# A change to a kernel

A Trainium2 kernel in raw Bass for eight cores. Each change is traced through the code before it is run; then its result is given, and at the end why.

## The inputs

From the reference program:

~~~python
D_MODEL = 1024
BATCH = 16
SEQ = 2048
DEPTH = 2
N_MIXERS = 2
N_HGRN_LAYERS = (DEPTH + N_MIXERS - 1) // N_MIXERS
N_CONV_LAYERS = DEPTH // N_MIXERS
MEM_LEN = 256
HGRN_HEADS = 8
HGRN_DIM = D_MODEL // HGRN_HEADS
HGRN_CHUNK = 64
CONV_WIDTH = 31
XATTN_HEADS = 4
XATTN_DIM = D_MODEL // XATTN_HEADS
D_FF = 2816
RMS_EPS = 1e-6
LN_EPS = 1e-5
kernel_name = "hgrn2_conformer_conv_interleaved_macaron_memxattn"
def setup_inputs(seed: int = 0) -> dict:
    key = jax.random.key(seed)
    ks = iter(jax.random.split(key, 40))
    D, F, L = D_MODEL, D_FF, DEPTH
    nA, nB = N_HGRN_LAYERS, N_CONV_LAYERS
    def w(shape, fan_in):
        return jax.random.normal(next(ks), shape, jnp.float32) * (fan_in ** -0.5)
    def gain(shape):
        return 1.0 + 0.02 * jax.random.normal(next(ks), shape, jnp.float32)
    def bias(shape):
        return 0.02 * jax.random.normal(next(ks), shape, jnp.float32)
    return {
        "x": jax.random.normal(next(ks), (BATCH, SEQ, D), jnp.float32),
        "mem": jax.random.normal(next(ks), (BATCH, MEM_LEN, D), jnp.float32),
        "ffn1_norm": gain((L, D)),
        "ffn1_w_in": w((L, D, 2 * F), D),
        "ffn1_w_out": w((L, F, D), F),
        "mix_norm": gain((L, D)),
        "hgrn_w_in": w((nA, D, 4 * D), D),
        "hgrn_head_norm": gain((nA, D)),
        "hgrn_w_out": w((nA, D, D), D),
        "hgrn_lb_logits": 0.1 * jax.random.normal(next(ks), (nA + 1, D), jnp.float32),
        "conv_w_in": w((nB, D, 2 * D), D),
        "conv_b_in": bias((nB, 2 * D)),
        "conv_dw": w((nB, CONV_WIDTH, D), CONV_WIDTH),
        "conv_dw_b": bias((nB, D)),
        "conv_ln_g": gain((nB, D)),
        "conv_ln_b": bias((nB, D)),
        "conv_w_out": w((nB, D, D), D),
        "conv_b_out": bias((nB, D)),
        "xattn_norm": gain((L, D)),
        "xattn_wq": w((L, D, D), D),
        "xattn_wkv": w((L, D, 2 * D), D),
        "xattn_wo": w((L, D, D), D),
        "ffn2_norm": gain((L, D)),
        "ffn2_w_in": w((L, D, 2 * F), D),
        "ffn2_w_out": w((L, F, D), F),
        "mem_norm": gain((D,)),
        "final_norm": gain((D,)),
    }
~~~

## The kernel

This version passes the check below. Parts that the changes do not touch are left out, as marked.

~~~python
import math
import numpy as np
import concourse.bass as bass
import concourse.mybir as mybir
from concourse.bass_utils import run_bass_kernel_spmd
F32 = mybir.dt.float32
BF16 = mybir.dt.bfloat16
AF = mybir.ActivationFunctionType
ALU = mybir.AluOpType
D = 1024
KC = 8
FF = 2816
FC = 22
MEM = 256
CW = 31
PAD = 32
N_CORES = 8
RMS_EPS = 1e-6
# ... lines 19 to 33 left out
class Meter:
# ... lines 35 to 43 left out
    def transpose(self, out, in_, identity):
        k = 4.0 if in_.dtype == F32 else 1.0
        self._set(max(60.0, k * in_.shape[0] * 0.4167 + 8), 230.0)
    def activation(self, out, in_, func, bias=0.0, scale=1.0, accum_out=None):
        p = sum(0.0 if type(a) in (int, float) else 93.0 for a in (bias, scale))
        q = 0.0 if accum_out is None else 190.0
        self._set(90 + p + q + 0.833 * cols(in_), 180.0, TABLES.get(func, 0))
    def _dve(self, n, rate, fixed=160.0):
        self._set(fixed + n * rate, 90.0)
    def tensor_tensor(self, out, in0, in1, op):
        self._dve(cols(out), 0.52 if narrow(out, in0, in1) else 1.04)
    def scalar_tensor_tensor(self, out, in0, scalar, in1, op0, op1):
        self._dve(cols(out), 1.04, 120.0 if cols(out) <= 128 else 160.0)
    def tensor_scalar(self, out, in0, scalar1, scalar2, op0, op1=None):
        two = 0.5 if onchip(out, in0) else 1.0
        self._dve(cols(out), 1.04 * two * (0.5 if narrow(out, in0) else 1.0))
    def tensor_copy(self, out, in_):
        two = 0.5 if onchip(out, in_) else 1.0
        self._dve(cols(out), 1.04 * two * (0.5 if narrow(out, in_) else 1.0))
    def reciprocal(self, out, in_):
        self._dve(cols(out), 6.25)
# ... lines 65 to 72 left out
    def dma_start(self, out, in_, allow_slow_non_contiguous=False):
        n = out.shape[0] * cols(out)
        self._set(60.0, 2000.0 + n * 4 / 230.0)
# ... lines 76 to 108 left out
class Prog:
# ... lines 110 to 114 left out
        self.place = []
        self.meter = Meter()
    def bank(self, pin=False):
        self.groups.append([])
        self.place.append(0)
        return len(self.groups) - 1
    def unpin(self, b):
        pass
    def op(self, eng, fn, reads=(), writes=(), dma=False):
        idx = len(self.ops)
        deps = set()
        for k in reads:
            w = self.last_w.get(k)
            if w is not None:
                deps.add(w)
        for k in writes:
            w = self.last_w.get(k)
            if w is not None:
                deps.add(w)
            deps.update(self.readers.get(k, ()))
        for k in reads:
            self.readers.setdefault(k, []).append(idx)
        opens = -1
        for k in writes:
            self.last_w[k] = idx
            self.readers[k] = []
        for k in set(reads) | set(writes):
            if k[0] == "ps":
                if not self.groups[k[1]]:
                    opens = k[1]
                self.groups[k[1]].append(idx)
        deps.discard(idx)
        m = self.meter
        fn(m)
        busy, late = m.busy, m.late
        if dma and eng == "pool":
            busy = 900.0
        elif eng == "pool":
            busy *= 2.0
        self.ops.append(dict(eng=eng, fn=fn, deps=deps, dma=dma, signal=False, busy=busy, late=late, table=m.table, opens=opens))
        return idx
# ... lines 156 to 159 left out
        after = [[] for _ in range(n)]
# ... lines 161 to 264 left out
    def emit(self, sems, dma_sems):
# ... lines 266 to 277 left out
        for e in ENGS:
            for o in per_eng[e]:
                if o["dma"]:
# ... lines 281 to 284 left out
                    o["sem"] = ("dma", s)
                    o["val"] = slot_cnt[s]
                elif o["signal"]:
                    cnt[e] += 1
                    o["sem"] = ("eng", e)
                    o["val"] = cnt[e]
        def semobj(s):
            return dma_sems[s[1]] if s[0] == "dma" else sems[s[1]]
        def run(eng_name, eng):
            waited = {}
            for o in per_eng[eng_name]:
                need = {}
                for d in o["deps"]:
                    p = ops[d]
                    if p["eng"] == "pe" and eng_name == "pe" and not p["dma"] and not o["dma"]:
# ... lines 300 to 303 left out
                if o["dma"] and o["prev"] > 0:
# ... lines 305 to 307 left out
                for s, v in sorted(need.items()):
                    if waited.get(s, 0) >= v:
                        continue
                    eng.wait_ge(semobj(s), v)
                    waited[s] = v
                ins = o["fn"](eng)
                if o["dma"]:
# ... lines 315 to 317 left out
            for o in per_eng[eng_name]:
                if o["dma"]:
                    s = o["sem"]
                    if waited.get(s, 0) < o["val"]:
                        eng.wait_ge(semobj(s), o["val"])
                        waited[s] = o["val"]
        return run
class ABuf:
    def __init__(self, arena, off_bytes, n, dtype):
        esz = 4 if dtype == F32 else 2
        assert off_bytes % 4 == 0
        nb = n * esz
        assert nb % 4 == 0
        self.off = off_bytes
        self.esz = esz
        self.n = n
        a = arena[:, off_bytes // 4:(off_bytes + nb) // 4]
        self.ap = a if dtype == F32 else a.bitcast(BF16)
        assert tuple(self.ap.shape) == (128, n), (self.ap.shape, n)
    def keys(self, lo=0, hi=None):
        hi = self.n if hi is None else hi
        b0 = self.off + lo * self.esz
        b1 = self.off + hi * self.esz
        return [("pg", i) for i in range(b0 // PG, (b1 - 1) // PG + 1)]
class Carver:
    def __init__(self, arena, nbytes):
        self.arena = arena
# ... lines 345 to 349 left out
    def take(self, n, dtype):
        esz = 4 if dtype == F32 else 2
        nb = (n * esz + PG - 1) // PG * PG
        assert self.off + nb <= self.nbytes, ("arena overflow", self.off, nb, self.nbytes)
        b = ABuf(self.arena, self.off, n, dtype)
        self.off += nb
        return b
def build(T=2048, NSEQ=2, stages=None, dump=None):
    NT = T // 128
    NB = T // 512
    ALL = ["ffn1_0", "mix_0", "xattn_0", "ffn2_0", "ffn1_1", "mix_1", "xattn_1", "ffn2_1", "final"]
    stages = ALL if stages is None else stages
# ... lines 362 to 364 left out
    x_d = din("x", [NSEQ, T, D])
    mem_d = din("mem", [NSEQ, MEM, D])
    ffn_norm_d = [din("ffn1_norm", [2, D]), din("ffn2_norm", [2, D])]
# ... lines 368 to 371 left out
    hg_hn_d = din("hgrn_head_norm", [1, D])
    hg_wout_d = din("hgrn_w_out", [1, D, D])
    hg_lb_d = din("hgrn_lb_logits", [2, D])
    cv_win_d = din("conv_w_in", [1, D, 2 * D])
    cv_bin_d = din("conv_b_in", [1, 2 * D])
    cv_dw_d = din("conv_dw", [1, CW, D])
    cv_dwb_d = din("conv_dw_b", [1, D])
    cv_lng_d = din("conv_ln_g", [1, D])
    cv_lnb_d = din("conv_ln_b", [1, D])
# ... lines 381 to 386 left out
    mem_norm_d = din("mem_norm", [D])
    fin_norm_d = din("final_norm", [D])
    y_d = nc.dram_tensor("y", [NSEQ, T, D], F32, kind="ExternalOutput").ap()
    dbg_d = nc.dram_tensor("dbg", [128, 8, 512], F32, kind="ExternalOutput").ap() if dump is not None else None
    HNT_B = KC * T * 2
    ARENA_B = HNT_B + 87 * 1024
    from contextlib import ExitStack
    es = ExitStack()
    with es:
        def sb(name, shape, dt):
            return es.enter_context(nc.sbuf_tensor(name, list(shape), dt))
        h = sb("h", [128, NT, D], F32)
        arena = sb("arena", [128, ARENA_B // 4], F32)
        gB = sb("gB", [128, 2, D], F32)
        hn_tok = sb("hn_tok", [128, 2, D], BF16)
        junk = sb("junk", [128, D], BF16)
        ident = sb("ident", [128, 128], BF16)
        identf = sb("identf", [128, 128], F32)
# ... lines 405 to 408 left out
        stat = sb("stat", [128, 3, 32], F32)
        vecs = sb("vecs", [128, 16, 8], F32)
        dwT = sb("dwT", [128, KC, CW], F32)
        memnT = sb("memnT", [128, KC, MEM], BF16)
        eg = sb("eg", [128, 3, 4], F32)
        ps = es.enter_context(nc.psum_tensor("ps", [128, 8, 512], F32))
# ... lines 415 to 417 left out
        P = Prog()
        CV = Carver(arena, ARENA_B)
        CV.base = HNT_B
        hnT_buf = ABuf(arena, 0, KC * T, BF16)
        hnT = hnT_buf.ap.rearrange("p (c t) -> p c t", t=T)
        memt_buf = ABuf(arena, ARENA_B - 8192, 2 * D, F32)
        memt = memt_buf.ap.rearrange("p (t d) -> p t d", d=D)
        dwtok_buf = ABuf(arena, ARENA_B - 8192 - 4096, D, F32)
        dwtok = dwtok_buf.ap[0:CW, :]
        V_LB, V_OML, V_NOML, V_HN, V_BA, V_BG, V_DWB, V_LNG, V_LNB, V_L0, V_L1, V_BT, V_NH, V_LC = range(14)
        def psk(b):
            return [("ps", b)]
        def psb(b):
# ... lines 431 to 439 stand in the diff
        P.op("pool", lambda e: e.memset(onesf[:], 1.0), writes=["onesf"])
        P.op("pool", lambda e: e.tensor_copy(out=ones[:], in_=onesf[:]), reads=["onesf"], writes=["ones"])
        P.op("pool", lambda e: e.affine_select(out=onesf[:], in_=onesf[:], pattern=[[1, 128]], compare_op=ALU.is_ge, fill=0.0, base=0, channel_multiplier=-1), reads=["onesf"], writes=["onesf"])
        P.op("pool", lambda e: e.tensor_copy(out=maskT[:], in_=onesf[:]), reads=["onesf"], writes=["maskT"])
        P.op("pool", lambda e: e.memset(rmask[:], 1.0), writes=["rmask"])
# ... lines 445 to 469 stand in the diff
        def norm_stats(src_tile_ap, col, rkeys):
            P.op("act", lambda e: e.activation(out=junk[:], in_=src_tile_ap, func=AF.Square, accum_out=stat[:, 0, col:col + 1]), reads=rkeys, writes=[("ss", col), "junk"])
        def norm_rstd(n):
            P.op("act", lambda e: e.activation(out=stat[:, 1, 0:n], in_=stat[:, 0, 0:n], func=AF.Sqrt, bias=RMS_EPS, scale=1.0 / D), reads=[("ss", c) for c in range(n)], writes=["sd"])
            P.op("dve", lambda e: e.reciprocal(out=stat[:, 2, 0:n], in_=stat[:, 1, 0:n]), reads=["sd"], writes=["rstd"])
        def begin_norm(gain_src):
            g = gslot[0] % 2
            gslot[0] += 1
            load_gain(g, gain_src)
            return g
        def block_rstd(blk):
            c0 = blk * 4
            for tt in range(c0, c0 + 4):
                norm_stats(h[:, tt, :], tt, [("h", tt)])
            P.op("act", lambda e: e.activation(out=stat[:, 1, c0:c0 + 4], in_=stat[:, 0, c0:c0 + 4], func=AF.Sqrt, bias=RMS_EPS, scale=1.0 / D), reads=[("ss", c) for c in range(c0, c0 + 4)], writes=[("sd", blk)])
            P.op("dve", lambda e: e.reciprocal(out=stat[:, 2, c0:c0 + 4], in_=stat[:, 1, c0:c0 + 4]), reads=[("sd", blk)], writes=[("rstd", blk)])
        def norm_block(blk, g, skip_rstd=False):
            if not skip_rstd:
                block_rstd(blk)
            for tt in range(blk * 4, blk * 4 + 4):
                s = tt % 2
                P.op("dve", lambda e, tt=tt, s=s: e.scalar_tensor_tensor(out=hn_tok[:, s, :], in0=h[:, tt, :], scalar=stat[:, 2, tt:tt + 1], in1=gB[:, g, :], op0=ALU.mult, op1=ALU.mult),
                     reads=[("h", tt), ("rstd", blk), ("gB", g)], writes=[("hn_tok", s)])
                b = P.bank()
                for c in range(KC):
                    P.op("pe", lambda e, c=c, s=s, b=b: e.transpose(out=psb16(b)[:, c * 128:(c + 1) * 128], in_=hn_tok[:, s, c * 128:(c + 1) * 128], identity=ident[:]),
                         reads=[("hn_tok", s), "ident"], writes=psk(b))
                eng = "act" if tt % 2 == 0 else "dve"
                if eng == "act":
                    fn = lambda e, tt=tt, b=b: e.activation(out=hnT[:, :, tt * 128:(tt + 1) * 128], in_=psb16(b).rearrange("p (c t) -> p c t", t=128), func=AF.Copy)
# ... lines 500 to 515 stand in the diff
            return hk_cache[blk]
        hk_cache = {}
        def wload(dst_ap, src_ap, wkeys):
            P.op("pool", lambda e: e.dma_start(out=dst_ap, in_=src_ap), writes=wkeys, dma=True)
# ... lines 520 to 526 stand in the diff
            NS = 3
            wi = [CV.take(KC * 512, BF16) for _ in range(NS)]
            wo = [CV.take(2 * D, BF16) for _ in range(NS)]
            sg = [CV.take(512, BF16) for _ in range(2)]
            act = [CV.take(2 * 512, BF16) for _ in range(3)]
            NG = FC // 2
            def load_group(g):
                s = g % NS
                wiv = wi[s].ap.rearrange("p (a k n) -> p a k n", a=2, n=256)
                f0 = g * 256
                wload(wiv[:, 0], win[:, f0:f0 + 256].rearrange("(k p) n -> p k n", p=128), wi[s].keys(0, KC * 256))
# ... lines 538 to 543 stand in the diff
            def gateup(g, blk, a):
                s = g % NS
                wiv = wi[s].ap.rearrange("p (a k n) -> p a k n", a=2, n=256)
                actv = act[a].ap.rearrange("p (j n) -> p j n", n=512)
                for j in range(2):
                    bg = P.bank()
                    bu = P.bank()
                    for (bb, ga) in ((bg, 0), (bu, 1)):
                        for k in range(KC):
                            P.op("pe", lambda e, bb=bb, ga=ga, k=k, j=j: e.matmul(psb(bb), lhsT=wiv[:, ga, k, j * 128:(j + 1) * 128], rhs=hnT[:, k, blk * 512:(blk + 1) * 512], start=(k == 0), stop=(k == KC - 1)),
                                 reads=wi[s].keys(ga * KC * 256, (ga + 1) * KC * 256) + hnT_keys(blk), writes=psk(bb))
                    P.op("act", lambda e, bg=bg, j=j: e.activation(out=sg[j].ap, in_=psb(bg), func=AF.Silu), reads=psk(bg), writes=sg[j].keys())
                    P.op("dve", lambda e, bu=bu, j=j: e.tensor_tensor(out=actv[:, j, :], in0=psb(bu), in1=sg[j].ap, op=ALU.mult),
                         reads=psk(bu) + sg[j].keys(), writes=act[a].keys(j * 512, (j + 1) * 512))
            def outproj(g, blk, a):
                s = g % NS
                wov = wo[s].ap.rearrange("p (j n) -> p j n", n=D)
                actv = act[a].ap.rearrange("p (j n) -> p j n", n=512)
                for t4 in range(4):
                    tt = blk * 4 + t4
                    for half in range(2):
                        bo = P.bank()
                        for j in range(2):
                            P.op("pe", lambda e, bo=bo, j=j, t4=t4, half=half: e.matmul(psb(bo), lhsT=actv[:, j, t4 * 128:(t4 + 1) * 128], rhs=wov[:, j, half * 512:(half + 1) * 512], start=(j == 0), stop=(j == 1)),
# ... lines 568 to 585 stand in the diff
            wq_d = xa_wq_d[layer]
            wkv_d = xa_wkv_d[layer]
            wo_d = xa_wo_d[layer]
            CV.reset()
            wq = CV.take(KC * D, BF16)
            wo = CV.take(KC * D, BF16)
            wkv = [CV.take(KC * 512, BF16) for _ in range(2)]
            kT = CV.take(KC * MEM, BF16)
            vsb = CV.take(2 * D, BF16)
# ... lines 595 to 610 left out
            for i in range(4):
                wv = wkv[i % 2].ap.rearrange("p (k n) -> p k n", n=512)
                if i < 2:
                    for c4 in range(4):
                        b = P.bank()
                        for k in range(KC):
                            P.op("pe", lambda e, b=b, k=k, c4=c4, wv=wv: e.matmul(ps[:, P.place[b], 0:MEM], lhsT=wv[:, k, c4 * 128:(c4 + 1) * 128], rhs=memnT[:, k, :], start=(k == 0), stop=(k == KC - 1)),
                                 reads=wkv[i % 2].keys() + ["memnT"], writes=psk(b))
                        P.op("act", lambda e, b=b, c=i * 4 + c4: e.activation(out=kTv[:, c, :], in_=ps[:, P.place[b], 0:MEM], func=AF.Copy, scale=float(256 ** -0.5)), reads=psk(b), writes=kT.keys())
                else:
                    for mt in range(2):
                        b = P.bank()
                        for k in range(KC):
                            P.op("pe", lambda e, b=b, k=k, mt=mt, wv=wv: e.matmul(psb(b), lhsT=memnT[:, k, mt * 128:(mt + 1) * 128], rhs=wv[:, k, :], start=(k == 0), stop=(k == KC - 1)),
                                 reads=wkv[i % 2].keys() + ["memnT"], writes=psk(b))
                        P.op("dve", lambda e, b=b, mt=mt, i=i: e.tensor_copy(out=vv[:, mt, (i - 2) * 512:(i - 1) * 512], in_=psb(b)), reads=psk(b), writes=vsb.keys())
# ... lines 627 to 631 left out
            def qproj(blk):
                for c in range(KC):
                    b = P.bank()
# ... lines 635 to 641 left out
            def woproj(blk):
                for t4 in range(4):
                    tt = blk * 4 + t4
                    for half in range(2):
                        b = P.bank()
# ... lines 647 to 649 left out
                        add_to_h(tt, half, b)
            pend_hook = [None]
            qproj(0)
            for blk in range(NB):
                def scores(hh, xs):
                    ev = expT[xs].ap.rearrange("p (t n) -> p t n", n=512)
                    for mt in range(2):
                        b = P.bank()
                        for j in range(2):
                            c = 2 * hh + j
                            P.op("pe", lambda e, b=b, j=j, c=c, mt=mt: e.matmul(psb(b), lhsT=kTv[:, c, mt * 128:(mt + 1) * 128], rhs=qTv[:, c, :], start=(j == 0), stop=(j == 1)),
                                 reads=kT.keys() + qT.keys(c * 512, (c + 1) * 512), writes=psk(b))
                        P.op("act", lambda e, b=b, mt=mt, ev=ev: e.activation(out=ev[:, mt, :], in_=psb(b), func=AF.Exp), reads=psk(b), writes=expT[xs].keys(mt * 512, (mt + 1) * 512))
                def attend(hh, xs):
                    ev = expT[xs].ap.rearrange("p (t n) -> p t n", n=512)
                    bd = P.bank()
                    for mt in range(2):
                        P.op("pe", lambda e, bd=bd, mt=mt, ev=ev: e.matmul(psb(bd), lhsT=ones[:], rhs=ev[:, mt, :], start=(mt == 0), stop=(mt == 1)),
                             reads=expT[xs].keys() + ["ones"], writes=psk(bd))
                    P.op("dve", lambda e, bd=bd, xs=xs: e.reciprocal(out=rB[xs].ap, in_=psb(bd)), reads=psk(bd), writes=rB[xs].keys())
                    for j in range(2):
                        c = 2 * hh + j
                        b = P.bank()
                        for mt in range(2):
                            P.op("pe", lambda e, b=b, c=c, mt=mt, ev=ev: e.matmul(psb(b), lhsT=vv[:, mt, c * 128:(c + 1) * 128], rhs=ev[:, mt, :], start=(mt == 0), stop=(mt == 1)),
                                 reads=vsb.keys() + expT[xs].keys(), writes=psk(b))
                        P.op("dve", lambda e, b=b, c=c, xs=xs: e.tensor_tensor(out=oTv[:, c, :], in0=psb(b), in1=rB[xs].ap, op=ALU.mult), reads=psk(b) + rB[xs].keys(), writes=oT.keys(c * 512, (c + 1) * 512))
# ... lines 677 to 681 left out
                if blk + 1 < NB:
                    qproj(blk + 1)
                if pend_hook[0] is not None:
                    hook(pend_hook[0])
                    pend_hook[0] = None
                woproj(blk)
                if hasattr(hook, "pre"):
                    hook.pre(blk)
                pend_hook[0] = blk
            hook(pend_hook[0])
        def emit_conv(hook):
# ... lines 693 to 700 left out
            dg = [CV.take(CW * 128, BF16) for _ in range(2)]
            u2b = [CV.take(512, BF16) for _ in range(2)]
            sq = [CV.take(512, BF16) for _ in range(2)]
            nrm = [CV.take(512, F32) for _ in range(2)]
            CH = Carver(arena, HNT_B) if HNT_B >= 31 * 1024 else CV
# ... lines 706 to 715 left out
            g = gslot[0] % 2
            gslot[0] += 1
            load_gain(g, cv_bout_d[0])
            def bout_add(tt):
                P.op("pool", lambda e: e.tensor_tensor(out=h[:, tt, :], in0=h[:, tt, :], in1=gB[:, g, :], op=ALU.add), reads=[("h", tt), ("gB", g)], writes=[("h", tt)])
# ... lines 721 to 750 left out
            def conv_outproj(blk):
                for t4 in range(4):
                    tt = blk * 4 + t4
# ... lines 754 to 825 left out
        def emit_hgrn(hook):
# ... lines 827 to 855 left out
            def proj(i):
                hd, blk = units[i]
# ... lines 858 to 860 left out
                def grp(a):
                    bb = P.bank()
# ... lines 863 to 867 left out
                P.op("act", lambda e: e.activation(out=A[t].ap, in_=psb(bf), func=AF.Tanh, scale=-0.5), reads=psk(bf), writes=A[t].keys())
# ... lines 869 to 873 left out
                P.op("act", lambda e: e.activation(out=Bf[t].ap, in_=A[t].ap, func=AF.Ln, scale=vecs[:, V_NH, hd:hd + 1], bias=vecs[:, V_BT, hd:hd + 1]), reads=A[t].keys() + [("vec", V_NH), ("vec", V_BT)], writes=Bf[t].keys())
                P.op("dve", lambda e: e.tensor_tensor_scan(out=Cf[t].ap, data0=rmask[:], data1=Bf[t].ap, initial=0.0, op0=ALU.mult, op1=ALU.add), reads=Bf[t].keys() + ["rmask"], writes=Cf[t].keys())
                P.op("act", lambda e: e.activation(out=Bf[t].ap, in_=Cf[t].ap, func=AF.Exp), reads=Cf[t].keys(), writes=Bf[t].keys())
                P.op("act", lambda e: e.activation(out=Cf[t].ap, in_=Cf[t].ap, func=AF.Exp, scale=-1.0, bias=vecs[:, V_LC, hd:hd + 1]), reads=Cf[t].keys() + [("vec", V_LC)], writes=Cf[t].keys())
                P.op("dve", lambda e: e.scalar_tensor_tensor(out=kg[t].ap, in0=A[t].ap, scalar=1.0, in1=Cf[t].ap, op0=ALU.add, op1=ALU.mult), reads=A[t].keys() + Cf[t].keys(), writes=kg[t].keys())
                P.op("pool", lambda e: e.tensor_tensor(out=qg[u].ap, in0=SQ[t].ap, in1=Bf[t].ap, op=ALU.mult), reads=SQ[t].keys() + Bf[t].keys(), writes=qg[u].keys())
                P.op("pool", lambda e: e.tensor_copy(out=eg[:, u, :], in_=quad(Bf[t])[:, :, 127]), reads=Bf[t].keys(), writes=[("eg", u)])
                yield
                bv = P.bank()
                for t4 in range(4):
                    for k in range(KC):
                        P.op("pe", lambda e, t4=t4, k=k: e.matmul(ps[:, P.place[bv], t4 * 128:(t4 + 1) * 128], lhsT=hnT[:, k, blk * 512 + t4 * 128:blk * 512 + (t4 + 1) * 128], rhs=v[:, 2, k, :], start=(k == 0), stop=(k == KC - 1)),
# ... lines 886 to 888 left out
            def rec(i):
                hd, blk = units[i]
# ... lines 891 to 893 left out
                bsc = P.bank()
                for c in range(4):
                    cs = slice(c * 128, (c + 1) * 128)
                    P.op("pe", lambda e, cs=cs: e.matmul(ps[:, P.place[bsc], cs], lhsT=kg[t].ap[:, cs], rhs=qg[u].ap[:, cs], start=True, stop=True), reads=kg[t].keys() + qg[u].keys(), writes=psk(bsc))
                bkt = P.bank()
                for c in range(4):
                    cs = slice(c * 128, (c + 1) * 128)
                    P.op("pe", lambda e, cs=cs: e.transpose(out=psb16(bkt)[:, cs], in_=kg[t].ap[:, cs], identity=ident[:]), reads=kg[t].keys() + ["ident"], writes=psk(bkt))
                P.op("dve", lambda e: e.tensor_copy(out=kgt[t].ap, in_=psb16(bkt)[:, 0:512]), reads=psk(bkt), writes=kgt[t].keys())
                P.op("dve", lambda e: e.tensor_tensor(out=scTv, in0=ps[:, P.place[bsc], :].rearrange("p (t n) -> p t n", n=128), in1=maskT[:, None, :].to_broadcast([128, 4, 128]), op=ALU.mult), reads=psk(bsc) + ["maskT"], writes=scT[t].keys())
                yield
                bds = P.bank()
                for c in range(4):
                    cs = slice(c * 128, (c + 1) * 128)
                    P.op("pe", lambda e, c=c, cs=cs: e.matmul(ps[:, P.place[bds], cs], lhsT=kgtv[:, c, :], rhs=vtv[:, c, :], start=True, stop=True), reads=kgt[t].keys() + vt[u].keys(), writes=psk(bds))
                for c in range(4):
                    cs = slice(c * 128, (c + 1) * 128)
                    if c == 0 and blk == 0:
                        P.op("dve", lambda e, cs=cs: e.tensor_copy(out=Uv[:, 0, :], in_=ps[:, P.place[bds], cs]), reads=psk(bds), writes=U[t].keys(0, 128))
# ... lines 913 to 917 left out
                    P.op("dve", lambda e, c=c, cs=cs, prev=prev, sc=sc: e.scalar_tensor_tensor(out=Uv[:, c, :], in0=prev, scalar=sc, in1=ps[:, P.place[bds], cs], op0=ALU.mult, op1=ALU.add),
                         reads=prevk + [sck] + psk(bds), writes=U[t].keys(c * 128, (c + 1) * 128))
                P.op("pool", lambda e: e.tensor_tensor(out=Sbv, in0=Uv, in1=eg[:, u, :, None].to_broadcast([128, 4, 128]), op=ALU.mult), reads=U[t].keys() + [("eg", u)], writes=Sb[t].keys())
                yield
                bo = P.bank()
                for c in range(4):
                    cs = slice(c * 128, (c + 1) * 128)
                    first = c == 0 and blk == 0
                    P.op("pe", lambda e, c=c, cs=cs, first=first: e.matmul(ps[:, P.place[bo], cs], lhsT=vtv[:, c, :], rhs=scTv[:, c, :], start=True, stop=first), reads=vt[u].keys() + scT[t].keys(), writes=psk(bo))
                    if first:
                        continue
                    pb, pbk = (quad(Sb[pt])[:, 3, :], Sb[pt].keys(384, 512)) if c == 0 else (Sbv[:, c - 1, :], Sb[t].keys((c - 1) * 128, c * 128))
                    P.op("pe", lambda e, cs=cs, pb=pb: e.matmul(ps[:, P.place[bo], cs], lhsT=pb, rhs=qg[u].ap[:, cs], start=False, stop=True), reads=pbk + qg[u].keys(), writes=psk(bo))
                P.op("act", lambda e: e.activation(out=sqo[t].ap, in_=psb(bo), func=AF.Square), reads=psk(bo), writes=sqo[t].keys())
                yield
                bs = P.bank()
                P.op("pe", lambda e: e.matmul(psb(bs), lhsT=ones[:], rhs=sqo[t].ap, start=True, stop=True), reads=sqo[t].keys() + ["ones"], writes=psk(bs))
                P.op("act", lambda e: e.activation(out=rs[t].ap, in_=psb(bs), func=AF.Ln, bias=RMS_EPS, scale=1.0 / 128), reads=psk(bs), writes=rs[t].keys())
                P.op("act", lambda e: e.activation(out=rs[t].ap, in_=rs[t].ap, func=AF.Exp, scale=-0.5), reads=rs[t].keys(), writes=rs[t].keys())
                P.op("pool", lambda e: e.tensor_tensor(out=rs[t].ap, in0=rs[t].ap, in1=gs[u].ap, op=ALU.mult), reads=rs[t].keys() + gs[u].keys(), writes=rs[t].keys())
                dst = ogT[hd % GH][blk]
                P.op("dve", lambda e: e.scalar_tensor_tensor(out=dst.ap, in0=psb(bo), scalar=vecs[:, V_HN, hd:hd + 1], in1=rs[t].ap, op0=ALU.mult, op1=ALU.mult), reads=psk(bo) + rs[t].keys() + [("vec", V_HN)], writes=dst.keys())
                yield
            def outp(i):
                hd, blk = units[i]
                if hd % GH != GH - 1:
                    return
                for t4 in range(4):
                    tt = blk * 4 + t4
                    for half in range(2):
                        b = P.bank()
# ... lines 949 to 952 left out
                        add_to_h(tt, half, b)
                    if t4 % 2:
                        yield
                if hd == KC - 1:
                    hook(blk)
            units = [(hd, blk) for hd in range(KC) for blk in range(NB)]
            n = len(units)
            load_head(0)
            def step(gen):
                if gen is not None:
                    next(gen, None)
            def drain(gen):
                if gen is not None:
                    for _ in gen:
                        pass
            for i in range(n + 2):
# ... lines 969 to 976 left out
                step(gr)
                step(go)
                step(gp)
                drain(gr)
                drain(go)
                drain(gp)
                if i < n and units[i][1] == 0 and units[i][0] + 1 < KC:
                    load_head(units[i][0] + 1)
# ... lines 985 to 1012 stand in the diff
                    seq_stages.append((xa_norm_d[layer], lambda hook, layer=layer: emit_xattn(layer, hook)))
                if "ffn2_%d" % layer in stages:
                    seq_stages.append((ffn_norm_d[1][layer], lambda hook, layer=layer: emit_ffn(1, layer, hook)))
            has_final = "final" in stages
# ... lines 1017 to 1025 stand in the diff
                    inner = lambda blk: final_block(blk, gf, sq_i)
                else:
# ... lines 1028 to 1035 stand in the diff
                for blk in range(NB):
# ... lines 1037 to 1044 stand in the diff
                        pre_done = set()
                        def hk(blk, gn=gn, pre_done=pre_done):
                            norm_block(blk, gn, skip_rstd=(blk in pre_done))
                        def hk_pre(blk, pre_done=pre_done):
                            block_rstd(blk)
                            pre_done.add(blk)
                        hk.pre = hk_pre
                    else:
                        hk = tail_hook_factory()
# ... lines 1054 to 1056 left out
        def _(e):
            run("sp", e)
# ... lines 1059 to 1075 left out
def kernel(**inputs):
    arrs = {k: np.ascontiguousarray(np.asarray(inputs[k], dtype=np.float32)) for k in _IN_NAMES}
    B, T, _ = arrs["x"].shape
    nseq = B // N_CORES
    nc = build(T=T, NSEQ=nseq)
    in_maps = []
    for c in range(N_CORES):
# ... lines 1083 to 1085 left out
        in_maps.append(m)
    res = run_bass_kernel_spmd(nc, in_maps, core_ids=list(range(N_CORES)))
    return np.concatenate([r["y"] for r in res.results], axis=0).astype(np.float32)
~~~

## The check

Each version is built for the chip and then run in the instruction-level simulator with its race detector on. The run must end, and the outputs must be finite and agree with the reference within bounds. A version can fail by a data race, a semaphore race, a deadlock, NaN or inf, wrong values, a read of memory that it has not written, or a refusal by the build. The simulator fills memory that was never written with NaN and refuses most reads of bytes that still belong to an earlier tile.

## Change 1, to the kernel above

~~~diff
--- before.py
+++ after.py
@@ -431,9 +431,10 @@
             return ps[:, P.place[b], :]
         def psb16(b):
             return ps[:, P.place[b], :].bitcast(BF16)
-        for blk in range(NB):
-            P.op("sp", lambda e, blk=blk: e.dma_start(out=h[:, blk * 4:(blk + 1) * 4, :], in_=x_d[0, blk * 512:(blk + 1) * 512, :].rearrange("(t p) d -> p t d", p=128)),
-                 writes=[("h", blk * 4 + i) for i in range(4)], dma=True)
+        def load_x_tile(sq, tt, eng="sp"):
+            P.op(eng, lambda e: e.dma_start(out=h[:, tt, :], in_=x_d[sq, tt * 128:(tt + 1) * 128, :]), writes=[("h", tt)], dma=True)
+        for tt in range(4):
+            load_x_tile(0, tt)
         P.op("pool", lambda e: e.memset(identf[:], 0.0), writes=["identf"])
         P.op("pool", lambda e: e.affine_select(out=identf[:], in_=identf[:], pattern=[[-1, 128]], compare_op=ALU.not_equal, fill=1.0, base=0, channel_multiplier=1), reads=["identf"], writes=["identf"])
         P.op("pool", lambda e: e.tensor_copy(out=ident[:], in_=identf[:]), reads=["identf"], writes=["ident"])
@@ -445,25 +446,26 @@
         P.op("pool", lambda e: e.memset(rmask[:].rearrange("p (c t) -> p c t", t=128)[:, :, 0:1], 0.0), reads=["rmask"], writes=["rmask"])
         def load_vec(slot, src):
             P.op("sp", lambda e: e.dma_start(out=vecs[:, slot, :], in_=src.rearrange("(c p) -> p c", p=128), allow_slow_non_contiguous=True), writes=[("vec", slot)], dma=True)
-        load_vec(V_L0, hg_lb_d[0])
-        load_vec(V_L1, hg_lb_d[1])
-        load_vec(V_HN, hg_hn_d[0])
-        load_vec(V_BA, cv_bin_d[0, 0:D])
-        load_vec(V_BG, cv_bin_d[0, D:2 * D])
-        load_vec(V_DWB, cv_dwb_d[0])
-        load_vec(V_LNG, cv_lng_d[0])
-        load_vec(V_LNB, cv_lnb_d[0])
-        P.op("dve", lambda e: e.tensor_tensor(out=vecs[:, V_LB, :], in0=vecs[:, V_L0, :], in1=vecs[:, V_L1, :], op=ALU.subtract), reads=[("vec", V_L0), ("vec", V_L1)], writes=[("vec", V_LB)])
-        P.op("act", lambda e: e.activation(out=vecs[:, V_LB, :], in_=vecs[:, V_LB, :], func=AF.Sigmoid), reads=[("vec", V_LB)], writes=[("vec", V_LB)])
-        P.op("dve", lambda e: e.tensor_scalar(out=vecs[:, V_OML, :], in0=vecs[:, V_LB, :], scalar1=-1.0, scalar2=1.0, op0=ALU.mult, op1=ALU.add), reads=[("vec", V_LB)], writes=[("vec", V_OML)])
-        P.op("dve", lambda e: e.tensor_scalar(out=vecs[:, V_NH, :], in0=vecs[:, V_OML, :], scalar1=-0.5, scalar2=None, op0=ALU.mult), reads=[("vec", V_OML)], writes=[("vec", V_NH)])
-        P.op("dve", lambda e: e.tensor_tensor(out=vecs[:, V_BT, :], in0=vecs[:, V_LB, :], in1=vecs[:, V_NH, :], op=ALU.subtract), reads=[("vec", V_LB), ("vec", V_NH)], writes=[("vec", V_BT)])
-        P.op("act", lambda e: e.activation(out=vecs[:, V_LC, :], in_=vecs[:, V_OML, :], func=AF.Ln, scale=0.5), reads=[("vec", V_OML)], writes=[("vec", V_LC)])
-        P.op("sp", lambda e: e.dma_start(out=dwtok[:], in_=cv_dw_d[0]), writes=dwtok_buf.keys(), dma=True)
-        b0 = P.bank()
-        for c in range(KC):
-            P.op("pe", lambda e, c=c: e.transpose(out=ps[:, P.place[b0], c * 32:c * 32 + CW], in_=dwtok[:, c * 128:(c + 1) * 128], identity=identf[0:CW, 0:CW]), reads=dwtok_buf.keys() + ["identf"], writes=psk(b0))
-        P.op("dve", lambda e: e.tensor_copy(out=dwT[:], in_=ps[:, P.place[b0], 0:256].rearrange("p (c j) -> p c j", j=32)[:, :, 0:CW]), reads=psk(b0), writes=["dwT"])
+        def load_vectors():
+            load_vec(V_L0, hg_lb_d[0])
+            load_vec(V_L1, hg_lb_d[1])
+            load_vec(V_HN, hg_hn_d[0])
+            load_vec(V_BA, cv_bin_d[0, 0:D])
+            load_vec(V_BG, cv_bin_d[0, D:2 * D])
+            load_vec(V_DWB, cv_dwb_d[0])
+            load_vec(V_LNG, cv_lng_d[0])
+            load_vec(V_LNB, cv_lnb_d[0])
+            P.op("dve", lambda e: e.tensor_tensor(out=vecs[:, V_LB, :], in0=vecs[:, V_L0, :], in1=vecs[:, V_L1, :], op=ALU.subtract), reads=[("vec", V_L0), ("vec", V_L1)], writes=[("vec", V_LB)])
+            P.op("act", lambda e: e.activation(out=vecs[:, V_LB, :], in_=vecs[:, V_LB, :], func=AF.Sigmoid), reads=[("vec", V_LB)], writes=[("vec", V_LB)])
+            P.op("dve", lambda e: e.tensor_scalar(out=vecs[:, V_OML, :], in0=vecs[:, V_LB, :], scalar1=-1.0, scalar2=1.0, op0=ALU.mult, op1=ALU.add), reads=[("vec", V_LB)], writes=[("vec", V_OML)])
+            P.op("dve", lambda e: e.tensor_scalar(out=vecs[:, V_NH, :], in0=vecs[:, V_OML, :], scalar1=-0.5, scalar2=None, op0=ALU.mult), reads=[("vec", V_OML)], writes=[("vec", V_NH)])
+            P.op("dve", lambda e: e.tensor_tensor(out=vecs[:, V_BT, :], in0=vecs[:, V_LB, :], in1=vecs[:, V_NH, :], op=ALU.subtract), reads=[("vec", V_LB), ("vec", V_NH)], writes=[("vec", V_BT)])
+            P.op("act", lambda e: e.activation(out=vecs[:, V_LC, :], in_=vecs[:, V_OML, :], func=AF.Ln, scale=0.5), reads=[("vec", V_OML)], writes=[("vec", V_LC)])
+            P.op("sp", lambda e: e.dma_start(out=dwtok[:], in_=cv_dw_d[0]), writes=dwtok_buf.keys(), dma=True)
+            b0 = P.bank()
+            for c in range(KC):
+                P.op("pe", lambda e, c=c: e.transpose(out=ps[:, P.place[b0], c * 32:c * 32 + CW], in_=dwtok[:, c * 128:(c + 1) * 128], identity=identf[0:CW, 0:CW]), reads=dwtok_buf.keys() + ["identf"], writes=psk(b0))
+            P.op("dve", lambda e: e.tensor_copy(out=dwT[:], in_=ps[:, P.place[b0], 0:256].rearrange("p (c j) -> p c j", j=32)[:, :, 0:CW]), reads=psk(b0), writes=["dwT"])
         def load_gain(slot, src):
             P.op("sp", lambda e: e.dma_start(out=gB[:, slot, :], in_=src.partition_broadcast(128)), writes=[("gB", slot)], dma=True)
         gslot = [0]
@@ -500,16 +502,20 @@
                 else:
                     fn = lambda e, tt=tt, b=b: e.tensor_copy(out=hnT[:, :, tt * 128:(tt + 1) * 128], in_=psb16(b).rearrange("p (c t) -> p c t", t=128))
                 P.op(eng, fn, reads=psk(b), writes=[k for c in range(KC) for k in hnT_buf.keys(c * T + tt * 128, c * T + (tt + 1) * 128)])
-        fin_stage = [ABuf(arena, ARENA_B - 16384 + i * 4096, D, F32) for i in range(2)]
+        fin_stage = [ABuf(arena, ARENA_B - 16384 + i * 4096, D, F32) for i in range(4)]
         fin_i = [0]
         def final_block(blk, g, sq_i):
-            block_rstd(blk)
             for tt in range(blk * 4, blk * 4 + 4):
-                fs = fin_stage[fin_i[0] % 2]
+                fs = fin_stage[fin_i[0] % 4]
                 fin_i[0] += 1
+                norm_stats(h[:, tt, :], tt, [("h", tt)])
+                P.op("act", lambda e, tt=tt: e.activation(out=stat[:, 1, tt:tt + 1], in_=stat[:, 0, tt:tt + 1], func=AF.Sqrt, bias=RMS_EPS, scale=1.0 / D), reads=[("ss", tt)], writes=[("sdt", tt), ("sd", blk)])
+                P.op("dve", lambda e, tt=tt: e.reciprocal(out=stat[:, 2, tt:tt + 1], in_=stat[:, 1, tt:tt + 1]), reads=[("sdt", tt), ("sd", blk)], writes=[("rt", tt), ("rstd", blk)])
                 P.op("dve", lambda e, tt=tt, fs=fs: e.scalar_tensor_tensor(out=fs.ap, in0=h[:, tt, :], scalar=stat[:, 2, tt:tt + 1], in1=gB[:, g, :], op0=ALU.mult, op1=ALU.mult),
-                     reads=[("h", tt), ("rstd", blk), ("gB", g)], writes=fs.keys())
+                     reads=[("h", tt), ("rt", tt), ("rstd", blk), ("gB", g)], writes=fs.keys())
                 P.op("sp", lambda e, tt=tt, fs=fs: e.dma_start(out=y_d[sq_i, tt * 128:(tt + 1) * 128, :], in_=fs.ap), reads=fs.keys(), writes=[("y", sq_i, tt)], dma=True)
+                if sq_i + 1 < NSEQ:
+                    load_x_tile(sq_i + 1, tt)
         def hnT_keys(blk):
             if blk not in hk_cache:
                 hk_cache[blk] = [k for c in range(KC) for k in hnT_buf.keys(c * T + blk * 512, c * T + (blk + 1) * 512)]
@@ -520,7 +526,7 @@
         def add_to_h(tt, half, b):
             P.op("dve", lambda e: e.tensor_tensor(out=h[:, tt, half * 512:(half + 1) * 512], in0=psb(b), in1=h[:, tt, half * 512:(half + 1) * 512], op=ALU.add),
                  reads=psk(b) + [("h", tt)], writes=[("h", tt)])
-        def emit_ffn(which, layer, hook):
+        def emit_ffn(which, layer, hook, middle=None, lead=None):
             win = ffn_win_d[which][layer]
             wout = ffn_wout_d[which][layer]
             CV.reset()
@@ -538,6 +544,8 @@
                 wload(wiv[:, 1], win[:, FF + f0:FF + f0 + 256].rearrange("(k p) n -> p k n", p=128), wi[s].keys(KC * 256, 2 * KC * 256))
                 wload(wo[s].ap.rearrange("p (j n) -> p j n", n=D), wout[f0:f0 + 256, :].rearrange("(j p) n -> p j n", p=128), wo[s].keys())
             load_group(0)
+            if lead is not None:
+                lead()
             load_group(1)
             ai = [0]
             pending = [None]
@@ -568,18 +576,22 @@
                                  reads=act[a].keys() + wo[s].keys(), writes=psk(bo))
                         P.op("dve", lambda e, bo=bo, tt=tt, half=half: e.scalar_tensor_tensor(out=h[:, tt, half * 512:(half + 1) * 512], in0=psb(bo), scalar=0.5, in1=h[:, tt, half * 512:(half + 1) * 512], op0=ALU.mult, op1=ALU.add),
                              reads=psk(bo) + [("h", tt)], writes=[("h", tt)])
-            for g in range(NG):
-                for blk in range(NB):
-                    a = ai[0] % 3
-                    ai[0] += 1
-                    gateup(g, blk, a)
-                    if pending[0] is not None:
-                        outproj(*pending[0])
-                        if pending[0][0] == NG - 1:
-                            hook(pending[0][1])
-                    pending[0] = (g, blk, a)
-                    if blk == 0 and g + 2 < NG:
-                        load_group(g + 2)
+            TAIL = 2
+            units = [(g, blk) for g in range(NG - TAIL) for blk in range(NB)]
+            units += [(g, blk) for blk in range(NB) for g in range(NG - TAIL, NG)]
+            for i, (g, blk) in enumerate(units):
+                a = ai[0] % 3
+                ai[0] += 1
+                gateup(g, blk, a)
+                if pending[0] is not None:
+                    outproj(*pending[0])
+                    if pending[0][0] == NG - 1:
+                        hook(pending[0][1])
+                pending[0] = (g, blk, a)
+                if blk == 0 and g + 2 < NG and g < NG - TAIL:
+                    load_group(g + 2)
+                if middle is not None and i == 5 * NB:
+                    middle()
             outproj(*pending[0])
             hook(pending[0][1])
         def emit_xattn(layer, hook):
@@ -985,28 +997,31 @@
                 if i < n and units[i][1] == 0:
                     load_out(units[i][0])
         for sq_i in range(NSEQ):
-            if any(st.startswith("xattn") for st in stages):
-                g = gslot[0] % 2
-                gslot[0] += 1
-                load_gain(g, mem_norm_d)
-                P.op("sp", lambda e, sq_i=sq_i: e.dma_start(out=memt[:], in_=mem_d[sq_i].rearrange("(t p) d -> p t d", p=128)), writes=memt_buf.keys(), dma=True)
-                for mt in range(2):
-                    norm_stats(memt[:, mt, :], 16 + mt, memt_buf.keys())
-                P.op("act", lambda e: e.activation(out=stat[:, 1, 16:18], in_=stat[:, 0, 16:18], func=AF.Sqrt, bias=RMS_EPS, scale=1.0 / D), reads=[("ss", 16), ("ss", 17)], writes=[("sd", "m")])
-                P.op("dve", lambda e: e.reciprocal(out=stat[:, 2, 16:18], in_=stat[:, 1, 16:18]), reads=[("sd", "m")], writes=[("rstd", "m")])
-                for mt in range(2):
-                    s = mt % 2
-                    P.op("dve", lambda e, mt=mt, s=s, g=g: e.scalar_tensor_tensor(out=hn_tok[:, s, :], in0=memt[:, mt, :], scalar=stat[:, 2, 16 + mt:17 + mt], in1=gB[:, g, :], op0=ALU.mult, op1=ALU.mult),
-                         reads=memt_buf.keys() + [("rstd", "m"), ("gB", g)], writes=[("hn_tok", s)])
-                    b = P.bank()
-                    for c in range(KC):
-                        P.op("pe", lambda e, c=c, s=s, b=b: e.transpose(out=psb16(b)[:, c * 128:(c + 1) * 128], in_=hn_tok[:, s, c * 128:(c + 1) * 128], identity=ident[:]),
-                             reads=[("hn_tok", s), "ident"], writes=psk(b))
-                    P.op("dve", lambda e, mt=mt, b=b: e.tensor_copy(out=memnT[:, :, mt * 128:(mt + 1) * 128], in_=psb16(b).rearrange("p (c t) -> p c t", t=128)), reads=psk(b), writes=["memnT"])
+            def middle(sq_i=sq_i):
+                if sq_i == 0:
+                    load_vectors()
+                if any(st.startswith("xattn") for st in stages):
+                    g = gslot[0] % 2
+                    gslot[0] += 1
+                    load_gain(g, mem_norm_d)
+                    P.op("sp", lambda e, sq_i=sq_i: e.dma_start(out=memt[:], in_=mem_d[sq_i].rearrange("(t p) d -> p t d", p=128)), writes=memt_buf.keys(), dma=True)
+                    for mt in range(2):
+                        norm_stats(memt[:, mt, :], 16 + mt, memt_buf.keys())
+                    P.op("act", lambda e: e.activation(out=stat[:, 1, 16:18], in_=stat[:, 0, 16:18], func=AF.Sqrt, bias=RMS_EPS, scale=1.0 / D), reads=[("ss", 16), ("ss", 17)], writes=[("sd", "m")])
+                    P.op("dve", lambda e: e.reciprocal(out=stat[:, 2, 16:18], in_=stat[:, 1, 16:18]), reads=[("sd", "m")], writes=[("rstd", "m")])
+                    for mt in range(2):
+                        s = mt % 2
+                        P.op("dve", lambda e, mt=mt, s=s, g=g: e.scalar_tensor_tensor(out=hn_tok[:, s, :], in0=memt[:, mt, :], scalar=stat[:, 2, 16 + mt:17 + mt], in1=gB[:, g, :], op0=ALU.mult, op1=ALU.mult),
+                             reads=memt_buf.keys() + [("rstd", "m"), ("gB", g)], writes=[("hn_tok", s)])
+                        b = P.bank()
+                        for c in range(KC):
+                            P.op("pe", lambda e, c=c, s=s, b=b: e.transpose(out=psb16(b)[:, c * 128:(c + 1) * 128], in_=hn_tok[:, s, c * 128:(c + 1) * 128], identity=ident[:]),
+                                 reads=[("hn_tok", s), "ident"], writes=psk(b))
+                        P.op("dve", lambda e, mt=mt, b=b: e.tensor_copy(out=memnT[:, :, mt * 128:(mt + 1) * 128], in_=psb16(b).rearrange("p (c t) -> p c t", t=128)), reads=psk(b), writes=["memnT"])
             seq_stages = []
             for layer in range(2):
                 if "ffn1_%d" % layer in stages:
-                    seq_stages.append((ffn_norm_d[0][layer], lambda hook, layer=layer: emit_ffn(0, layer, hook)))
+                    seq_stages.append((ffn_norm_d[0][layer], lambda hook, layer=layer: emit_ffn(0, layer, hook, middle if layer == 0 else None, lead if layer == 0 and sq_i == 0 else None)))
                 if "mix_%d" % layer in stages:
                     seq_stages.append((mix_norm_d[layer], (lambda hook: emit_hgrn(hook)) if layer == 0 else (lambda hook: emit_conv(hook))))
                 if "xattn_%d" % layer in stages:
@@ -1017,9 +1032,6 @@
             def store_block(blk, sq_i=sq_i):
                 for tt in range(blk * 4, blk * 4 + 4):
                     P.op("sp", lambda e, tt=tt: e.dma_start(out=y_d[sq_i, tt * 128:(tt + 1) * 128, :], in_=h[:, tt, :]), reads=[("h", tt)], writes=[("y", sq_i, tt)], dma=True)
-            def load_x_block(sq, blk):
-                P.op("sp", lambda e: e.dma_start(out=h[:, blk * 4:(blk + 1) * 4, :], in_=x_d[sq, blk * 512:(blk + 1) * 512, :].rearrange("(t p) d -> p t d", p=128)),
-                     writes=[("h", blk * 4 + i) for i in range(4)], dma=True)
             def tail_hook_factory(sq_i=sq_i):
                 if has_final:
                     gf = begin_norm(fin_norm_d)
@@ -1028,8 +1040,6 @@
                     inner = store_block
                 def tail(blk):
                     inner(blk)
-                    if sq_i + 1 < NSEQ:
-                        load_x_block(sq_i + 1, blk)
                 return tail
             if not seq_stages:
                 hk = tail_hook_factory()
@@ -1037,8 +1047,15 @@
                     hk(blk)
             else:
                 g0 = begin_norm(seq_stages[0][0])
-                for blk in range(NB):
-                    norm_block(blk, g0)
+                def lead(g0=g0):
+                    for blk in range(1, NB):
+                        for tt in range(blk * 4, blk * 4 + 4):
+                            load_x_tile(0, tt, "pool")
+                        norm_block(blk, g0)
+                norm_block(0, g0)
+                if sq_i > 0:
+                    for blk in range(1, NB):
+                        norm_block(blk, g0)
                 for i, (gsrc, emit_fn) in enumerate(seq_stages):
                     if i + 1 < len(seq_stages):
                         gn = begin_norm(seq_stages[i + 1][0])
~~~

### Trace

1. The diff, in order.
- Hunk 1: the four block loads of `h` become `load_x_tile`; only tiles 0 to 3 load up front, on sp.
- Hunk 2: vector loads, lower-bound arithmetic and `dwT` transposes move into `load_vectors()`.
- Hunk 3: `fin_stage` grows from 2 to 4 buffers. `final_block` works per tile with new keys `("sdt", tt)` and `("rt", tt)`, and loads the next sequence's tile.
- Hunks 4 and 5: `emit_ffn` takes `middle` and `lead`; `lead()` runs after `load_group(0)`.
- Hunk 6: the FFN unit order becomes group-major for groups 0 to 8, block-major for 9 and 10; `middle()` runs at `i == 5 * NB`.
- Hunk 7: the memory norm moves into `middle`, passed to `ffn1_0`.
- Hunks 8 to 10: block loads leave the tail; `lead` loads and normalises blocks 1 to 3.

2. First writes of `h`. Does every tile get data before its first read? Tiles 0 to 3 are written by sp loads with `writes=[("h", tt)]`. `norm_block(0, g0)` then reads ("h", 0..3) and takes those loads as dependencies. For sq 0, blocks 1, 2, 3 are loaded in `lead`: `load_x_tile(0, tt, "pool")` for tt 4..7, then `norm_block(1, g0)`, and so on to 15. `lead` is passed only when `layer == 0 and sq_i == 0`, and the full stage list has `ffn1_0` first. It runs inside `emit_ffn` before the unit loop, so hnT of blocks 1 to 3 has a recorded writer before `gateup(0, 1, a)` reads `hnT_keys(1)`. The name `lead` is looked up when the stage lambda is called, after `def lead`. For sq 1, blocks 1 to 3 go through `if sq_i > 0`. All blocks are covered exactly once.

3. Is a plain load on the Pool queue legal? Source and destination are both fp32, [128, 1024], HBM to SBUF, each partition one contiguous 4 KiB run. The Trainium skill gives GpSimd as the software descriptor generator that handles plain DMAs. Queue order there is not completion order, but the readers on act and dve depend on the DMA op, and `emit` waits on its full `o["val"]`. The slot assignment lines are left out; the printed part shows a wait on `o["prev"]` before a slot is reused. Nothing in the change alters that path.

4. FFN units with NB = 4, NG = 11. `units` holds 36 entries for g 0..8, then (9,0), (10,0), (9,1), (10,1), ..., (10,3): 44 in all, each pair once. Trip 0: gateup(0,0), nothing pending, `load_group(2)`. Trip 4: gateup(1,0), outproj(0,3), load_group(3) into slot 0, whose group 0 has had its last use emitted. Trip 32: gateup(8,0), outproj(7,3), load_group(10) into slot 1, last used by group 7. Group 9 went into slot 0 at trip 28 after outproj(6,3). So groups 9 and 10 sit in slots 0 and 1 for the whole tail, and `g < NG - TAIL` keeps any further load away. Each wi and wo view is chosen by `g % NS`, agreeing with that.

5. Could the tail ordering normalise a block too early? Trip 36 is gateup(9,0) with outproj(8,3). Trip 37 is gateup(10,0) with outproj(9,0). Trip 38 is gateup(9,1), outproj(10,0), then hook(0). By then all eleven groups have added into block 0 and both tail gateups of block 0 have read hnT. Hook 0 overwrites only hnT columns 0..511; trips 38 onward read other columns. The last hook(3) follows the final outproj(10,3). `act` alternates over three slots with one pending entry, so a written slot is never the pending one. Sums per tile still run in group order.

6. Closures in that loop. `g` and `blk` are now rebound by `enumerate`, yet the late lambdas sit in `gateup` and `outproj`, whose own parameters hold the values. `middle` captures `sq_i` as a default. Its statistics lambdas use constants, and its gain lambda has `g=g`. No late-bound value shifts.

7. `middle` at trip 20, unit (5, 0). Does its arena space collide with FFN buffers? In bytes past HNT_B: wi 3 x 8192 = 24576, wo 3 x 4096 = 12288, sg 2 x 1024 = 2048, act 3 x 2048 = 6144; 45056 in all. `dwtok_buf` starts at 89088 - 12288 = 76800, `memt_buf` at 80896. They are disjoint, by about 31 KB. The PSUM banks come from fresh `P.bank()` groups, with all transposes before the one copy, and the copy reads only the 31 written columns of each 32.

8. Consumers of what moved. `vecs` is read by HGRN and conv, `dwT` by conv, `memnT` by cross-attention; all are emitted after stage 0, so they find writers under the same keys. Within `load_vectors`, V_L0 and V_L1 loads precede the subtraction, then Sigmoid, OML, NH, BT and LC in dependency order. `identf` was written by Pool at the start. For sq 1 the write to `memnT` meets the readers of sq 0's second cross-attention through `self.readers`. `load_vectors` runs only for sq 0, and the vectors persist.

9. Gain slots are the delicate place, because the mem gain is now taken after two others. In sq 0: g0 takes slot 0, gn for the mixer takes slot 1, and `middle` takes counter 2, slot 0. Is slot 0 still wanted? The four norm_blocks using g0 are emitted before trip 20, by `lead` or ahead of it, and the new `gB` load depends on them through ("gB", 0). The hooks at the end of ffn1_0 use slot 1, untouched. Next, begin_norm takes counter 3, slot 1, after those hooks are emitted, again with a dependency on its readers. Conv takes one slot more while its hook's gain is in the other. In sq 1 the same pattern holds from whichever parity: p, p+1, then p again.

10. `final_block` keys. For tt = 0: Square writes ("ss", 0); Sqrt writes ("sdt", 0) and ("sd", 0); reciprocal reads both and writes ("rt", 0) and ("rstd", 0); the scaling reads both. For tt = 1, Sqrt writing ("sd", 0) waits for reciprocal 0, and reciprocal 1 writing ("rstd", 0) waits for scaling 0. So when sq 1's `block_rstd(0)` writes columns 0..3 through ("sd", 0), waiting on the last reader orders it after all four earlier ones by the chain. Same for ("rstd", 0). The column keys alone would have given no direct dependency on the shared names; here both are listed.

11. `fin_stage`: four 4096-byte buffers from ARENA_B - 16384 end exactly at ARENA_B. In ffn2_1 the carver ends at 45056, below 72704. Buffer reuse at the fifth tile waits for the y store through page keys, as does sq 1's `memt` load over the last two buffers. `load_x_tile(1, tt)` writes ("h", tt) after Square and scaling have read it; the y store reads `fs`, not `h`. `sq_i + 1 < NSEQ` stops the load in sq 1.

12. New operand shapes are [128, 1] SBUF slices of fp32 `stat` for Sqrt and reciprocal, ordinary for ACT and VectorE; `RMS_EPS` is a bias already in use. The left-out scheduler receives dependencies pointing only to earlier ops, so the printed code creates no cycle.

13. Weighing: no fault was found. The riskiest new access is the memory gain loaded into g0's slot in mid-FFN; `writes=[("gB", slot)]` against the norm_block reads of `("gB", g)` closes it. Remaining doubt lies in the unseen scheduler and DMA slot lines. The forecast is that the version passes.

Verdict before the run: it passes the check (chance of passing: 92 in 100).

### Result

The version passed the check. It also gave the right result on a Trainium2 chip.

## Why change 1 passed

A near version read memory that it had not written, or went out of bounds:

~~~text
RuntimeError: Attempt to read data for sbuf tensor h (id: 6) accessed memory that's uninitialized
~~~

From that version to this one (the hunks that bear on the fault; one other is left out):

~~~diff
--- before.py
+++ after.py
@@ -528,5 +527,5 @@
             P.op("dve", lambda e: e.tensor_tensor(out=h[:, tt, half * 512:(half + 1) * 512], in0=psb(b), in1=h[:, tt, half * 512:(half + 1) * 512], op=ALU.add),
                  reads=psk(b) + [("h", tt)], writes=[("h", tt)])
-        def emit_ffn(which, layer, hook, middle=None):
+        def emit_ffn(which, layer, hook, middle=None, lead=None):
             win = ffn_win_d[which][layer]
             wout = ffn_wout_d[which][layer]
@@ -545,11 +544,8 @@
                 wload(wiv[:, 1], win[:, FF + f0:FF + f0 + 256].rearrange("(k p) n -> p k n", p=128), wi[s].keys(KC * 256, 2 * KC * 256))
                 wload(wo[s].ap.rearrange("p (j n) -> p j n", n=D), wout[f0:f0 + 256, :].rearrange("(j p) n -> p j n", p=128), wo[s].keys())
-            first = which == 0 and layer == 0 and not started
             load_group(0)
-            if first:
-                for tt in range(4, NT):
-                    load_x_tile(0, tt, "pool")
+            if lead is not None:
+                lead()
             load_group(1)
-            started.append(1)
             ai = [0]
             pending = [None]
@@ -1026,5 +1022,5 @@
             for layer in range(2):
                 if "ffn1_%d" % layer in stages:
-                    seq_stages.append((ffn_norm_d[0][layer], lambda hook, layer=layer: emit_ffn(0, layer, hook, middle if layer == 0 else None)))
+                    seq_stages.append((ffn_norm_d[0][layer], lambda hook, layer=layer: emit_ffn(0, layer, hook, middle if layer == 0 else None, lead if layer == 0 and sq_i == 0 else None)))
                 if "mix_%d" % layer in stages:
                     seq_stages.append((mix_norm_d[layer], (lambda hook: emit_hgrn(hook)) if layer == 0 else (lambda hook: emit_conv(hook))))
@@ -1052,6 +1048,13 @@
             else:
                 g0 = begin_norm(seq_stages[0][0])
-                for blk in range(NB):
-                    norm_block(blk, g0)
+                def lead(g0=g0):
+                    for blk in range(1, NB):
+                        for tt in range(blk * 4, blk * 4 + 4):
+                            load_x_tile(0, tt, "pool")
+                        norm_block(blk, g0)
+                norm_block(0, g0)
+                if sq_i > 0:
+                    for blk in range(1, NB):
+                        norm_block(blk, g0)
                 for i, (gsrc, emit_fn) in enumerate(seq_stages):
                     if i + 1 < len(seq_stages):
~~~

The riskiest place is the first read of `h` tiles 4 to 15. Only tiles 0 to 3 are loaded up front. `lead` calls `load_x_tile(0, tt, "pool")` for a block's four tiles and only then `norm_block(blk, g0)`, for `blk` 1, 2, 3.

The deciding rule comes from the code. `op` takes a read's dependency from `self.last_w.get(k)` at the moment the op is recorded. A write recorded later is never awaited by that read; instead the write waits for the read, through `self.readers`.

The near version recorded `for blk in range(NB): norm_block(blk, g0)` first and loaded tiles 4 to 15 only inside `emit_ffn`. In the first sequence the reads of ("h", 4) and above therefore found no writer. The message names `h` as uninitialized. It does not name the instruction; the likely one is a `Square` in `block_rstd`, the first reader of such a tile.

In the passing version `lead` still runs after `load_group(0)`, but load and normalisation are recorded together, before any `gateup` reads hnT. For `sq_i > 0` the tiles come from `final_block`, recorded in the previous sequence, so normalising all blocks at once is safe there.

The trace in hindsight. The forecast was right. Step 2 decided it: it follows the loads of tiles 4..7 into `norm_block(1, g0)` and places `lead` before `gateup(0, 1, a)`. Recounted: 36 + 8 = 44 units; 24576 + 12288 + 2048 + 6144 = 45056 bytes, against 76800 for `dwtok_buf` and 72704 for `fin_stage`; groups 9 and 10 in slots 0 and 1. Step 9's gain slot is closed by its keys, but the near run shows that step 2's order of recording was the place that breaks. Steps 3 and 12 rested partly on left-out lines, the DMA slot assignment and the scheduler; the pass settles both for the simulator, and the chip run gave the right result.

To carry over. When loads are deferred in a builder that derives dependencies from the order of recording, check for each tile that its load is recorded before its first reader, in the first sequence and in later ones separately.
